# A change to a kernel

A Trainium2 kernel in Tile for eight cores. Each change is traced through the code before it is run; then its result is given, and at the end why.

## The inputs

From the reference program:

~~~python
D_MODEL = 2048
BATCH = 1
SEQ = 512
DEPTH = 1
D_MIX = D_MODEL
D_A = D_MIX // 2
D_B = D_MIX - D_A
N_HEADS_A = 8
HD_A = D_A // N_HEADS_A
N_GROUPS_B = 8
CHUNK = 128
CONV_W = 3
EMB_DIM = 33
N_BANDS = (EMB_DIM - 1) // 2
FILTER_ORDER = 64
DECAY_TARGET = 1e-2
FAST_DECAY_PCT = 0.3
SLOW_DECAY_PCT = 1.5
D_FF = 5504
D_IN = 2 * D_A + 3 * D_B
EPS = 1e-6
kernel_name = "hybrid_sgu_hyena_convglu_encoder"
_first_inputs = setup_float32
_narrow_inputs = setup_float32
~~~

The reference program's inputs, by name, type and shape, before any split over the cores:

~~~text
x: bfloat16 [1, 512, 2048]
norm1_g: bfloat16 [1, 2048]
w_in: bfloat16 [1, 2048, 5120]
sgu_norm_g: bfloat16 [1, 1024]
sgu_w: bfloat16 [1, 8, 128, 128]
sgu_b: bfloat16 [1, 8, 128]
hy_conv_w: bfloat16 [1, 3, 3072]
hy_conv_b: bfloat16 [1, 3072]
hy_f_w1: bfloat16 [1, 33, 64]
hy_f_b1: bfloat16 [1, 64]
hy_f_w2: bfloat16 [1, 64, 64]
hy_f_b2: bfloat16 [1, 64]
hy_f_w3: bfloat16 [1, 64, 64]
hy_f_b3: bfloat16 [1, 64]
hy_f_freq: bfloat16 [1, 64]
hy_f_wout: bfloat16 [1, 64, 2048]
hy_d_skip: bfloat16 [1, 1024]
outnorm_a_g: bfloat16 [1, 1024]
outnorm_b_g: bfloat16 [1, 1024]
w_out: bfloat16 [1, 2048, 2048]
norm2_g: bfloat16 [1, 2048]
ffn_w_up: bfloat16 [1, 2048, 11008]
ffn_dw_w: bfloat16 [1, 3, 5504]
ffn_dw_b: bfloat16 [1, 5504]
ffn_w_down: bfloat16 [1, 5504, 2048]
final_g: bfloat16 [2048]
~~~

## The kernel

This version passes the check below.

~~~python
import math
import numpy as np
import concourse.bass as bass
from concourse import mybir
F32 = mybir.dt.float32
BF = mybir.dt.bfloat16
ALU = mybir.AluOpType
ACT = mybir.ActivationFunctionType
AX = mybir.AxisListType
ALL = ("core_a", "core_b", "hbm")
GROUPS = [list(range(8))]
L = 512
D = 2048
DB = 1024
FF = 688
EPS = 1e-6
SPLIT = 254
def input_shard_spec():
    return {
        "sgu_norm_g": (None, ALL),
        "sgu_w": (None, ALL, None, None),
        "sgu_b": (None, ALL, None),
        "hy_d_skip": (None, ALL),
        "outnorm_a_g": (None, ALL),
        "outnorm_b_g": (None, ALL),
        "w_out": (None, None, ALL),
        "norm2_g": (None, ALL),
        "ffn_dw_w": (None, None, ALL),
        "ffn_dw_b": (None, ALL),
        "ffn_w_down": (None, ALL, None),
        "final_g": (ALL,),
    }
def _tables():
    f32 = np.float32
    t = np.linspace(0.0, 1.0, L, dtype=f32)[:, None]
    w = (f32(2.0 * math.pi / L) * np.arange(L, dtype=f32))[:, None]
    f = np.linspace(1e-4, 15, 16, dtype=f32)[None]
    z = np.concatenate([t, np.cos(f * w), -np.sin(f * w)], axis=-1).astype(f32)
    hi, lo = math.log(1e-2) / 0.3, math.log(1e-2) / 1.5
    deltas = np.abs(np.linspace(lo, hi, DB, dtype=f32))
    win = np.exp(-t * deltas[None]).astype(f32)
    winb = win.copy()
    winb[0] = 0.0
    window = np.stack([win.reshape(L, 8, 128), winb.reshape(L, 8, 128)], axis=2)
    n = np.arange(L, dtype=np.float64) + 0.5
    th = 2.0 * np.pi * np.outer(n, n) / 1024.0
    half = (np.pi * n / 1024.0).reshape(4, 128).T
    rot = np.concatenate([np.cos(half), np.sin(half), -np.sin(half)], axis=1).astype(f32)
    bf = mybir.dt.np(BF) if hasattr(mybir.dt, "np") else None
    if bf is None:
        import ml_dtypes
        bf = ml_dtypes.bfloat16
    return dict(
        zT=np.ascontiguousarray(np.concatenate([z.T, np.ones((1, L), f32)], axis=0)),
        window=window.astype(bf),
        ctab=np.cos(th).astype(bf),
        stab=np.sin(th).astype(bf),
        rot=np.ascontiguousarray(rot),
        ident=np.eye(128).astype(bf),
    )
def kernel(tc, ins, outs):
    from contextlib import ExitStack
    with ExitStack() as st:
        _body(tc, ins, outs, st)
def _body(tc, ins, outs, st):
    nc = tc.nc
    V, S, G, T, SP = nc.vector, nc.scalar, nc.gpsimd, nc.tensor, nc.sync
    tb = {k: nc.inline_tensor(v, name="tb_" + k) for k, v in _tables().items()}
    SYNC = mybir.DependencyInfo(mybir.DependencyClass.Sync, mybir.DependencyReason.DATA)
    keep = st.enter_context(tc.sbuf_pool(name="keep", bufs=1))
    ps = st.enter_context(tc.psum_pool(name="ps", bufs=8))
    def bank(dt=F32):
        return ps.tile([128, 512 if dt == F32 else 1024], dt, name="bank", tag="b")
    def sb(shape, dt, name, **kw):
        return keep.tile(shape, dt, name=name, **kw)
    def after(inst, dep):
        tc.add_manual_dep(inst.ins, dep.ins.name, SYNC, reason="pace")
    YA_t = sb([128, 4160], BF, "YA")
    YB_t = [sb([128, 2048], BF, f"YB{h}") for h in range(2)]
    X2_t = [sb([128, 8, 2, 260], BF, f"X2_{h}") for h in range(2)]
    def r8(ap):
        return ap.rearrange("p (r f) -> p r f", r=8)
    YA = r8(YA_t[:])
    YB = [r8(t[:]) for t in YB_t]
    OD = [r8(YA_t[:, 0:2048]), r8(YA_t[:, 2048:4096]), YB[0]]
    OD3 = [r8(YB_t[1][:, 0:1024]), r8(YB_t[1][:, 1024:2048])]
    FG = [X2_t[i // 2][:, :, i % 2, 0:258] for i in range(4)]
    ZS = sb([128, 8, 4], F32, "ZS")
    YSB = [sb([128, 8, 2], F32, f"YSB{h}") for h in range(2)]
    shared = [YA_t, *YB_t, *X2_t, ZS, *YSB]
    cc = st.enter_context(
        tc.collective(replica_groups=GROUPS, shared_outs=[t[:] for t in shared], sems=20)
    )
    sem_i = iter(cc.sems)
    st.enter_context(tc.manual_schedule())
    def allgather(dst, src):
        sem = next(sem_i)
        inc = cc.remote_dma_broadcast_einops(dst, src, remote_sem=sem, repeat="R p f -> S p R f")
        cc.wait_inc(sem, inc, acquire=[dst])
    def alltoall(dst, src):
        sem = next(sem_i)
        inc = cc.remote_dma_broadcast_einops(dst, src, remote_sem=sem, rearrange="R p S f -> S p R f")
        cc.wait_inc(sem, inc, acquire=[dst])
    x = ins["x"][0]
    xv = x.rearrange("(c p) d -> p c d", p=128)
    wi = ins["w_in"][0].rearrange("(k p) n -> p k n", p=128)
    wu = ins["ffn_w_up"][0].rearrange("(k p) n -> p k n", p=128)
    rowsG = sb([16, 128], BF, "rowsG")
    wf = sb([65, 3, 64], BF, "wf")
    frB = sb([65, 64], BF, "frB")
    zT = sb([34, 512], F32, "zT", tag="zT")
    ident = sb([128, 128], BF, "ident")
    xq = [sb([128, 4, 512], BF, f"xq{q}", tag=f"xq{q}") for q in range(4)]
    SP.dma_start(out=ident[:], in_=tb["ident"][:, :])
    SP.dma_start(out=xq[0][:], in_=xv[:, :, 0:512])
    SP.dma_start(out=rowsG[:], in_=ins["norm1_g"][0].rearrange("(k c) -> k c", c=128))
    SP.dma_start(out=xq[1][:], in_=xv[:, :, 512:1024])
    SP.dma_start(out=zT[:], in_=tb["zT"][:, :])
    SP.dma_start(out=xq[2][:], in_=xv[:, :, 1024:1536])
    wsrc = sb([128, 512], BF, "wsrc")
    V.memset(wsrc[:], 0.5)
    one = sb([128, 1], F32, "one")
    V.memset(one[:], 0.0)
    S.activation(one[:], one[:], ACT.Sin)
    hT = [sb([65, 512], F32, f"mlp_h{i}", tag=f"mlp_h{i}") for i in range(2)]
    for t in hT:
        V.memset(t[64:65, :], 1.0)
    G.dma_start(out=frB[:], in_=ins["hy_f_freq"][0].partition_broadcast(65))
    G.dma_start(out=wf[0:33, 0, :], in_=ins["hy_f_w1"][0])
    G.dma_start(out=wf[33:34, 0, :], in_=ins["hy_f_b1"][:, :])
    G.dma_start(out=wf[0:64, 1, :], in_=ins["hy_f_w2"][0])
    G.dma_start(out=wf[64:65, 1, :], in_=ins["hy_f_b2"][:, :])
    G.dma_start(out=wf[0:64, 2, :], in_=ins["hy_f_w3"][0])
    G.dma_start(out=wf[64:65, 2, :], in_=ins["hy_f_b3"][:, :])
    def warm(n, w=512):
        p = bank()
        for i in range(n):
            T.matmul(p[:, 0:w], lhsT=wsrc[:, 0:128], rhs=wsrc[:, 0:w], start=True, stop=True)
    pid = SP.partition_id()
    w5 = {}
    last = []
    def ld(out, in_, dep=2, extra=None):
        i = SP.dma_start(out=out, in_=in_)
        if dep and len(last) >= dep:
            after(i, last[-dep])
        if extra is not None:
            after(i, extra)
        last.append(i)
        return i
    def load_w(nm, blk, dep=2):
        t = sb([128, 16, 128], BF, "w_" + nm, tag="w_" + nm)
        src = wi[:, :, bass.ds(pid * 128 + blk * 1024, 128)]
        ld(t[:, 0:8, :], src[:, 0:8, :], dep)
        ld(t[:, 8:16, :], src[:, 8:16, :], dep)
        w5[nm] = t
    load_w("av", 1, 0)
    ld(xq[3][:], xv[:, :, 1536:2048], 0)
    load_w("v", 4, 0)
    hw = sb([64, 2, 128], BF, "hw")
    wo_f = ins["hy_f_wout"][0].rearrange("k (s n) -> k s n", s=2)
    ld(hw[:], wo_f[:, :, bass.ds(pid * 128, 128)], 0)
    win = sb([128, 4, 256], BF, "win", tag="win")
    ld(
        win[:],
        tb["window"].rearrange("(a p) r s c -> p a (r s c)", p=128)[:, :, bass.ds(pid * 256, 256)],
        0,
    )
    rowsC = sb([4, 3, 128], BF, "rowsC")
    ld(
        rowsC[0:3, :, :],
        ins["hy_conv_w"][0].rearrange("k (s n) -> k s n", s=3)[:, :, bass.ds(pid * 128, 128)],
        0,
    )
    ld(
        rowsC[3:4, :, :],
        ins["hy_conv_b"].rearrange("k (s n) -> k s n", s=3)[:, :, bass.ds(pid * 128, 128)],
        0,
    )
    load_w("x1", 3, 0)
    ctab = sb([128, 4, 512], BF, "ctab", tag="ctab")
    stab = sb([128, 4, 512], BF, "stab", tag="stab")
    ld(ctab[:], tb["ctab"].rearrange("(a p) f -> p a f", p=128), 3)
    ld(stab[:], tb["stab"].rearrange("(a p) f -> p a f", p=128), 3)
    load_w("au", 0)
    load_w("x0", 2)
    xown = sb([128, 4, 256], BF, "xown")
    ld(xown[:], xv[:, :, bass.ds(pid * 256, 256)])
    wo = sb([128, 16, 256], BF, "wo", tag="wo")
    wo_src = ins["w_out"][0].rearrange("(k p) n -> p k n", p=128)
    ld(wo[:, 0:8, :], wo_src[:, 0:8, :])
    ld(wo[:, 8:16, :], wo_src[:, 8:16, :])
    CUTS = ((0, 256), (256, 512), (512, 688))
    wg = sb([128, 16, FF], BF, "wg")
    def load_wg(i, extra=None):
        a, b = CUTS[i]
        for k in (0, 8):
            ld(wg[:, k : k + 8, a:b], wu[:, k : k + 8, bass.ds(pid * FF + a, b - a)], 2, extra)
    load_wg(0)
    ones_b = sb([128, 128], BF, "ones_b")
    G.memset(ones_b[:], 1.0)
    ones_f = sb([128, 128], F32, "ones_f")
    G.memset(ones_f[:], 1.0)
    mhalf = sb([128, 8], F32, "mhalf")
    G.memset(mhalf[:], -0.5)
    rowsB = sb([6, 128], BF, "rowsB")
    G.dma_start(out=rowsB[0:2, :], in_=ins["norm2_g"][0].rearrange("(k c) -> k c", c=128))
    for i, nm in enumerate(["sgu_norm_g", "hy_d_skip", "outnorm_a_g", "outnorm_b_g"]):
        G.dma_start(out=rowsB[2 + i : 3 + i, :], in_=ins[nm][:, :])
    rowsD = sb([4, FF], BF, "rowsD")
    G.dma_start(out=rowsD[0:3, :], in_=ins["ffn_dw_w"][0])
    G.dma_start(out=rowsD[3:4, :], in_=ins["ffn_dw_b"][:, :])
    sgw = sb([128, 128], BF, "sgw")
    G.dma_start(out=sgw[:], in_=ins["sgu_w"][0, 0])
    sgb = sb([128, 128], BF, "sgb")
    G.dma_start(out=sgb[:], in_=ins["sgu_b"][0, 0].partition_broadcast(128))
    rot = sb([128, 12], F32, "rot")
    G.dma_start(out=rot[:], in_=tb["rot"][:, :])
    gfin = sb([128, 256], BF, "gfin")
    G.dma_start(out=gfin[:], in_=ins["final_g"][:].partition_broadcast(128))
    def rsqrt_cols(src, scale, n, name):
        m = sb([128, n], F32, name + "_m")
        V.tensor_scalar(m[:], src, scale, EPS, ALU.mult, ALU.add)
        r = sb([128, n], F32, name)
        G.tensor_tensor(r[:], m[:], mhalf[:, 0:n], ALU.pow)
        return r
    def stat_cols(src, n, scale, name):
        s = sb([128, n], F32, name + "_t")
        V.tensor_reduce(s[:], src.rearrange("p r c -> p c r"), AX.X, ALU.add)
        return rsqrt_cols(s[:], scale, n, name)
    def spread_diag(cols, n, name):
        dg = sb([128, n, 128], F32, name + "_d", tag="dg")
        for c in range(n):
            V.tensor_scalar(dg[:, c, :], ident[:], cols[:, c : c + 1], None, ALU.mult)
        return dg
    def spread_mm(dg, n, name):
        p = bank()
        for c in range(n):
            T.matmul(p[:, c * 128 : (c + 1) * 128], lhsT=ones_f[:], rhs=dg[:, c, :], start=True, stop=True)
        out = sb([128, n * 128], F32, name)
        S.copy(out[:], p[:, 0 : n * 128])
        return out
    warm(8)
    pA = bank(BF)
    T.transpose(pA[:, 0:16], rowsG[:], ident[0:16, 0:16])
    colA = sb([128, 16], F32, "colA")
    V.tensor_copy(colA[:], pA[:, 0:16])
    xT = sb([128, 16, 512], BF, "xT", tag="xT")
    ssx = sb([128, 4, 4], F32, "ssx")
    def x_in(q):
        for kk in range(4):
            p = bank(BF)
            for c in range(4):
                T.transpose(p[:, c * 128 : (c + 1) * 128], xq[q][:, c, kk * 128 : (kk + 1) * 128], ident[:])
            k = q * 4 + kk
            V.tensor_scalar(xT[:, k, :], p[:, 0:512], colA[:, k : k + 1], None, ALU.mult)
        for c in range(4):
            if c == 3 and q == 3:
                jv = sb([128, 512], BF, "junkv", tag="junkv")
                V.scalar_tensor_tensor(
                    jv[:], xq[q][:, c, :], 1.0, xq[q][:, c, :], ALU.mult, ALU.mult, accum_out=ssx[:, c, q : q + 1]
                )
            else:
                junk = sb([128, 512], BF, "junk", tag="junk")
                S.activation(junk[:], xq[q][:, c, :], ACT.Square, accum_out=ssx[:, c, q : q + 1])
    fw = sb([65, 3, 64], F32, "fw")
    MAGIC = 12582912.0
    h3 = sb([64, 512], BF, "mlp_h2")
    mlp_in = [zT, hT[0], hT[1]]
    mlp_out = [hT[0], hT[1], h3]
    def mlp_prep(i):
        n = 34 if i == 0 else 65
        V.scalar_tensor_tensor(
            fw[0:n, i, :], wf[0:n, i, :], 1.0 / (2.0 * math.pi), frB[0:n, :], ALU.mult, ALU.mult
        )
    def mlp(i):
        n = 34 if i == 0 else 65
        p = bank()
        T.matmul(p[0:64, :], lhsT=fw[0:n, i, :], rhs=mlp_in[i][0:n, :], start=True, stop=True)
        kk = sb([64, 512], F32, "mlp_k", tag="mlp_k")
        V.tensor_scalar(kk[:], p[0:64, :], MAGIC, MAGIC, ALU.add, ALU.subtract)
        u = sb([64, 512], F32, "mlp_u", tag="mlp_u")
        V.tensor_tensor(u[:], p[0:64, :], kk[:], ALU.subtract)
        S.activation(mlp_out[i][0:64, :], u[:], ACT.Sin, scale=2.0 * math.pi * (1.0 - 2e-7))
    pav = [bank() for _ in range(4)]
    def av(q):
        for c in range(4):
            for k in range(4 * q, 4 * q + 4):
                T.matmul(
                    pav[c][:, 0:128],
                    lhsT=xT[:, k, c * 128 : (c + 1) * 128],
                    rhs=w5["av"][:, k, :],
                    start=k == 0,
                    stop=k == 15,
                )
    x_in(0)
    x_in(1)
    warm(2)
    x_in(2)
    mlp_prep(0)
    warm(1)
    mlp(0)
    av(0)
    av(1)
    mlp_prep(1)
    mlp_prep(2)
    x_in(3)
    mlp(1)
    av(2)
    av(3)
    p_v = bank()
    def chan_part(p, nm, ks):
        for k in ks:
            T.matmul(p[:], lhsT=w5[nm][:, k, :], rhs=xT[:, k, :], start=k == 0, stop=k == 15)
    chan_part(p_v, "v", range(0, 4))
    ssx1 = sb([128, 4], F32, "ssx1")
    V.tensor_reduce(ssx1[:], ssx[:], AX.X, ALU.add)
    r1 = rsqrt_cols(ssx1[:], 1.0 / D, 4, "r1")
    mlp(2)
    dg1 = spread_diag(r1, 4, "R1")
    chan_part(p_v, "v", range(4, 10))
    R1 = spread_mm(dg1, 4, "R1")
    pB = bank(BF)
    T.transpose(pB[:, 0:6], rowsB[:], ident[0:6, 0:6])
    for s in range(3):
        T.transpose(pB[:, 8 + 4 * s : 12 + 4 * s], rowsC[:, s, :], ident[0:4, 0:4])
    for i in range(6):
        w = 128 if i < 5 else 48
        T.transpose(pB[0:w, 24 + 4 * i : 28 + 4 * i], rowsD[:, i * 128 : i * 128 + w], ident[0:4, 0:4])
    T.transpose(pB[:, 128:256], sgw[:], ident[:])
    colB = sb([128, 48], F32, "colB")
    V.tensor_copy(colB[:, 0:6], pB[:, 0:6])
    V.tensor_copy(colB[:, 8:20], pB[:, 8:20])
    V.tensor_copy(colB[:, 24:44], pB[:, 24:44])
    V.tensor_copy(colB[0:48, 44:48], pB[0:48, 44:48])
    sgT = sb([128, 128], BF, "sgT")
    V.tensor_copy(sgT[:], pB[:, 128:256])
    g2c, sgn_g, dsk, oga, ogb = colB[:, 0:2], colB[:, 2:3], colB[:, 3:4], colB[:, 4:5], colB[:, 5:6]
    def cw(s, k):
        return colB[:, 8 + 4 * s + k : 9 + 4 * s + k]
    def dw(i, k, w=128):
        return colB[0:w, 24 + 4 * i + k : 25 + 4 * i + k]
    chan_part(p_v, "v", range(10, 16))
    gv = sb([128, 4, 128], F32, "gv", tag="gv")
    zss = sb([128, 4], F32, "zss")
    for c in range(4):
        S.activation(gv[:, c, :], pav[c][:, 0:128], ACT.Gelu, scale=r1[:, c : c + 1])
    for c in range(4):
        j2 = sb([128, 128], F32, "j2", tag="j2")
        S.activation(j2[:], gv[:, c, :], ACT.Square, accum_out=zss[:, c : c + 1])
    allgather(ZS[:], zss[:])
    hfb = sb([128, 4, 256], F32, "hfb", tag="xq0")
    hab = sb([128, 4, 256], BF, "hab", tag="hab")
    AB = sb([128, 4, 256], BF, "AB", tag="AB")
    def conv_ops(s, pre, o, t0, t1, slot):
        a = sb([128, 512], F32, "cva", tag=slot)
        V.tensor_scalar(a[:, t0:t1], pre[:, 1 + t0 : 1 + t1], cw(s, 1), cw(s, 3), ALU.mult, ALU.add)
        V.scalar_tensor_tensor(a[:, t0:t1], pre[:, t0:t1], cw(s, 0), a[:, t0:t1], ALU.mult, ALU.add)
        V.scalar_tensor_tensor(o[:, t0:t1], pre[:, 2 + t0 : 2 + t1], cw(s, 2), a[:, t0:t1], ALU.mult, ALU.add)
    def pre_tile(nm):
        pre = sb([128, 514], BF, "pre_" + nm, tag="pre_" + nm)
        V.memset(pre[:, 0:1], 0.0)
        V.memset(pre[:, 513:514], 0.0)
        return pre
    pre_v, pre_x1, pre_x0 = pre_tile("v"), pre_tile("x1"), pre_tile("x0")
    bv = sb([128, 512], BF, "bv")
    bx1 = sb([128, 512], BF, "bx1")
    bx0 = sb([128, 512], F32, "bx0")
    for c in range(4):
        p = bank()
        T.matmul(
            p[:, 0:256],
            lhsT=h3[:, c * 128 : (c + 1) * 128],
            rhs=hw[:].rearrange("k s n -> k (s n)"),
            start=True,
            stop=True,
        )
        V.tensor_tensor(hfb[:, c, :], p[:, 0:256], win[:, c, :], ALU.mult)
        S.activation(hab[:, c, :], hfb[:, c, :], ACT.Abs)
    G.tensor_tensor(AB[:, :, 0:128], hfb[:, :, 0:128], hfb[:, :, 128:256], ALU.add)
    G.tensor_tensor(AB[:, :, 128:256], hfb[:, :, 0:128], hfb[:, :, 128:256], ALU.subtract)
    V.tensor_tensor(pre_v[:, 1:513], p_v[:], R1[:], ALU.mult)
    conv_ops(2, pre_v, bv, 0, 512, "cva0")
    p_x1 = bank()
    chan_part(p_x1, "x1", range(16))
    V.tensor_tensor(pre_x1[:, 1:513], p_x1[:], R1[:], ALU.mult)
    conv_ops(1, pre_x1, bx1, 0, 512, "cva1")
    u = sb([128, 512], BF, "u", tag="u")
    V.tensor_tensor(u[:], bv[:], bx1[:], ALU.mult)
    pl = bank()
    for c in range(4):
        for s in range(2):
            T.matmul(
                pl[:, 0:1],
                lhsT=hab[:, c, s * 128 : (s + 1) * 128],
                rhs=ones_b[:, 0:1],
                start=c == 0 and s == 0,
                stop=c == 3 and s == 1,
            )
    il1 = sb([128, 1], F32, "il1")
    KCS = sb([128, 4, 2, 128], F32, "KCS", tag="xq3")
    KSC = sb([128, 4, 2, 128], F32, "KSC", tag="xq1")
    def kspec(f):
        p = bank()
        for j, tab in enumerate((ctab, stab)):
            for c in range(4):
                T.matmul(
                    p[:, j * 256 : (j + 1) * 256],
                    lhsT=tab[:, c, f * 128 : (f + 1) * 128],
                    rhs=AB[:, c, :],
                    start=c == 0,
                    stop=c == 3,
                )
        cs, sn, nsn = rot[:, f : f + 1], rot[:, 4 + f : 5 + f], rot[:, 8 + f : 9 + f]
        tk = sb([128, 2, 128], F32, "tk", tag=f"tk{f % 2}")
        S.activation(tk[:, 0, :], p[:, 0:128], ACT.Copy, scale=cs)
        S.activation(tk[:, 1, :], p[:, 128:256], ACT.Copy, scale=nsn)
        V.scalar_tensor_tensor(KCS[:, f, 0, :], p[:, 256:384], sn, tk[:, 0, :], ALU.mult, ALU.add)
        V.scalar_tensor_tensor(KCS[:, f, 1, :], p[:, 384:512], cs, tk[:, 1, :], ALU.mult, ALU.add)
        G.tensor_copy(KSC[:, f, 0, :], KCS[:, f, 1, :])
        G.tensor_copy(KSC[:, f, 1, :], KCS[:, f, 0, :])
    for f in range(2):
        kspec(f)
    zs1 = sb([128, 4], F32, "zs1")
    V.tensor_reduce(zs1[:], ZS[:].rearrange("p r c -> p c r"), AX.X, ALU.add)
    rv = rsqrt_cols(zs1[:], 1.0 / DB, 4, "rv")
    zv = sb([128, 4, 128], BF, "zv", tag="zv")
    V.tensor_tensor(zv[:], gv[:], rv[:].unsqueeze(2).broadcast_to([128, 4, 128]), ALU.mult)
    kspec(2)
    pu = bank(BF)
    for c in range(4):
        T.transpose(pu[:, c * 128 : (c + 1) * 128], u[:, c * 128 : (c + 1) * 128], ident[:])
    un = sb([128, 4, 128], BF, "un", tag="un")
    S.copy(un[:], pu[:, 0:512])
    kspec(3)
    V.tensor_scalar(il1[:], pl[:, 0:1], EPS, 512.0, ALU.add, ALU.mult)
    V.reciprocal(il1[:], il1[:])
    ud = sb([128, 512], F32, "ud", tag="ud")
    G.tensor_scalar(ud[:], u[:], dsk, None, ALU.mult)
    p_au = bank()
    chan_part(p_au, "au", range(12))
    psg = bank()
    for c in range(4):
        T.matmul(psg[:, c * 128 : (c + 1) * 128], lhsT=zv[:, c, :], rhs=sgT[:], start=True, stop=True)
    chan_part(p_au, "au", range(12, 16))
    sp_ = sb([128, 512], F32, "sp_", tag="mlp_h1")
    V.scalar_tensor_tensor(
        sp_[:].rearrange("p (c i) -> p c i", c=4),
        psg[:].rearrange("p (c i) -> p c i", c=4),
        sgn_g,
        sgb[:].unsqueeze(1).broadcast_to([128, 4, 128]),
        ALU.mult,
        ALU.add,
    )
    tu = sb([128, 512], F32, "tu", tag="mlp_u")
    V.tensor_tensor(tu[:], p_au[:], R1[:], ALU.mult)
    zu = sb([128, 512], F32, "zu", tag="mlp_h0")
    S.activation(zu[:], tu[:], ACT.Gelu)
    ya = sb([128, 512], F32, "ya", tag="zT")
    V.tensor_tensor(ya[:], sp_[:], zu[:], ALU.mult)
    yas = sb([128, 520], BF, "yas", tag="yas")
    sqa = sb([128, 512], BF, "sqa", tag="sqa")
    S.activation(sqa[:], ya[:], ACT.Square)
    S.activation(yas[:, 0:512], ya[:], ACT.Copy, scale=oga)
    pf = []
    for g in range(2):
        p = bank()
        q = bank()
        for ff in range(2):
            f = 2 * g + ff
            for j, tab in enumerate((ctab, stab)):
                for c in range(4):
                    T.matmul(
                        p[:, (2 * ff + j) * 128 : (2 * ff + j + 1) * 128],
                        lhsT=tab[:, c, f * 128 : (f + 1) * 128],
                        rhs=un[:, c, :],
                        start=c == 0,
                        stop=c == 3,
                    )
        pf.append(p)
        if g == 0:
            psa = q
    p_x0 = bank()
    def x0_part(ks, a, b):
        for k in ks:
            T.matmul(p_x0[:, a:b], lhsT=w5["x0"][:, k, :], rhs=xT[:, k, a:b], start=k == 0, stop=k == 15)
    x0_part(range(8), 0, 258)
    for c in range(4):
        T.matmul(psa[:, c : c + 1], lhsT=sqa[:, c * 128 : (c + 1) * 128], rhs=ones_b[:, 0:1], start=True, stop=True)
    S.copy(yas[:, 512:520].bitcast(F32), psa[:, 0:4])
    allgather(r8(YA_t[:].bitcast(F32)), yas[:].bitcast(F32))
    x0_part(range(8, 16), 0, 258)
    p_x0b = bank()
    for k in range(16):
        T.matmul(p_x0b[:, 0:254], lhsT=w5["x0"][:, k, :], rhs=xT[:, k, 258:512], start=k == 0, stop=k == 15)
    YC = sb([128, 4, 128], BF, "YC")
    YS = sb([128, 4, 128], BF, "YS")
    prod = sb([128, 2, 2, 2, 128], F32, "prod", tag="xq2")
    for g in range(2):
        v2 = pf[g][:].rearrange("p (f j c) -> p f j c", f=2, j=2)
        V.tensor_tensor(prod[:, 0], v2, KCS[:, 2 * g : 2 * g + 2], ALU.mult)
        V.tensor_tensor(prod[:, 1], v2, KSC[:, 2 * g : 2 * g + 2], ALU.mult)
        V.tensor_tensor(YC[:, 2 * g : 2 * g + 2, :], prod[:, 0, :, 0, :], prod[:, 0, :, 1, :], ALU.subtract)
        V.tensor_tensor(YS[:, 2 * g : 2 * g + 2, :], prod[:, 1, :, 0, :], prod[:, 1, :, 1, :], ALU.add)
    pst = bank()
    def stat_b(h):
        for c in range(2):
            T.matmul(
                pst[:, 2 * h + c : 2 * h + c + 1],
                lhsT=sqb[h][:, c * 128 : (c + 1) * 128],
                rhs=ones_b[:, 0:1],
                start=True,
                stop=True,
            )
        s = sb([128, 2], F32, f"sb_ss{h}")
        S.copy(s[:], pst[:, 2 * h : 2 * h + 2])
        allgather(YSB[h][:], s[:])
    def pa_mm(c):
        p = bank()
        for k in range(8):
            T.matmul(p[:, 0:256], lhsT=YA[:, k, c * 128 : (c + 1) * 128], rhs=wo[:, k, :], start=k == 0, stop=k == 7)
        return p
    def conv_b(t0, t1, slot):
        a = sb([128, 512], F32, "cva", tag=slot)
        S.activation(a[:, t0:t1], pre_x0[:, 1 + t0 : 1 + t1], ACT.Identity, scale=cw(0, 1), bias=cw(0, 3))
        V.scalar_tensor_tensor(a[:, t0:t1], pre_x0[:, t0:t1], cw(0, 0), a[:, t0:t1], ALU.mult, ALU.add)
        V.scalar_tensor_tensor(bx0[:, t0:t1], pre_x0[:, 2 + t0 : 2 + t1], cw(0, 2), a[:, t0:t1], ALU.mult, ALU.add)
    pinv = [bank(), bank()]
    yb = sb([128, 512], F32, "yb", tag="mlp_u")
    tyb = sb([128, 512], F32, "tyb", tag="mlp_k")
    sqb = [sb([128, 256], BF, f"sqb{h}") for h in range(2)]
    V.tensor_tensor(pre_x0[:, 1:259], p_x0[:, 0:258], R1[:, 0:258], ALU.mult)
    conv_b(0, 256, "cva0")
    V.tensor_tensor(pre_x0[:, 259:513], p_x0b[:, 0:254], R1[:, 258:512], ALU.mult)
    cvb = sb([128, 512], F32, "cva", tag="cva1")
    S.activation(cvb[:, 256:512], pre_x0[:, 257:513], ACT.Identity, scale=cw(0, 1), bias=cw(0, 3))
    pa = []
    for h in range(2):
        sl = slice(h * 256, (h + 1) * 256)
        i = 0
        for f in range(4):
            for lhs, tab in ((YC, ctab), (YS, stab)):
                T.matmul(pinv[h][:, 0:256], lhsT=lhs[:, f, :], rhs=tab[:, f, sl], start=i == 0, stop=i == 7)
                i += 1
        if h == 1:
            pa.append(pa_mm(0))
            stat_b(0)
            pa.append(pa_mm(1))
            pa.append(pa_mm(2))
            V.scalar_tensor_tensor(
                cvb[:, 256:512], pre_x0[:, 256:512], cw(0, 0), cvb[:, 256:512], ALU.mult, ALU.add
            )
            ra = stat_cols(YA[:, :, 512:520].bitcast(F32), 4, 1.0 / DB, "ra")
            V.scalar_tensor_tensor(
                bx0[:, 256:512], pre_x0[:, 258:514], cw(0, 2), cvb[:, 256:512], ALU.mult, ALU.add
            )
        V.scalar_tensor_tensor(tyb[:, sl], pinv[h][:, 0:256], il1[:], ud[:, sl], ALU.mult, ALU.add)
        V.tensor_tensor(yb[:, sl], tyb[:, sl], bx0[:, sl], ALU.mult)
        S.activation(sqb[h][:], yb[:, sl], ACT.Square)
        ybs = sb([128, 256], BF, f"ybs{h}")
        V.tensor_scalar(ybs[:], yb[:, sl], ogb, None, ALU.mult)
        allgather(YB[h], ybs[:])
    stat_b(1)
    x2f = sb([128, 4, 256], F32, "x2f")
    xa = sb([128, 4, 256], F32, "xa")
    def pa_ev(c, p):
        V.scalar_tensor_tensor(xa[:, c, :], p[:, 0:256], ra[:, c : c + 1], xown[:, c, :], ALU.mult, ALU.add)
    R2 = []
    xs = [sb([128, 258], BF, f"xs{c}") for c in range(4)]
    first_pb = []
    rb = [None, None]
    pb = {}
    def pb_mm(c, ks):
        h, c2 = c // 2, c % 2
        if c not in pb:
            pb[c] = bank()
        for k in ks:
            i = T.matmul(
                pb[c][:, 0:256],
                lhsT=YB[h][:, k, c2 * 128 : (c2 + 1) * 128],
                rhs=wo[:, 8 + k, :],
                start=k == 0,
                stop=k == 7,
            )
            if k == 0 and c2 == 0:
                first_pb.append(i)
    xb_t = {}
    def pb_xb(c):
        h, c2 = c // 2, c % 2
        xb = sb([128, 256], BF, "xb", tag=f"xb{c2}")
        V.scalar_tensor_tensor(xb[:], pb[c][:, 0:256], rb[h][:, c2 : c2 + 1], xa[:, c, :], ALU.mult, ALU.add)
        xb_t[c] = xb
    def pb_t(c):
        h, c2 = c // 2, c % 2
        xb = xb_t[c]
        pt = bank(BF)
        for j in range(2):
            T.transpose(pt[:, j * 128 : (j + 1) * 128], xb[:, j * 128 : (j + 1) * 128], ident[:])
        jx = sb([128, 256], BF, "jx", tag="jx")
        S.activation(jx[:], xb[:], ACT.Square, accum_out=xs[c][:, 256:258].bitcast(F32))
        V.tensor_scalar(xs[c][:, 0:128], pt[:, 0:128], g2c[:, 0:1], None, ALU.mult)
        V.tensor_scalar(xs[c][:, 128:256], pt[:, 128:256], g2c[:, 1:2], None, ALU.mult)
        allgather(X2_t[h][:, :, c2, 0:258].bitcast(F32), xs[c][:].bitcast(F32))
    def x2_keep(c):
        h, c2 = c // 2, c % 2
        V.scalar_tensor_tensor(
            x2f[:, c, :], pb[c][:, 0:256], rb[h][:, c2 : c2 + 1], xa[:, c, :], ALU.mult, ALU.add
        )
    for c in (0, 1):
        pa_ev(c, pa[c])
    rb[0] = stat_cols(YSB[0][:], 2, 1.0 / DB, "rb0")
    pb_mm(0, range(8))
    pb_xb(0)
    pb_mm(1, range(4))
    pb_t(0)
    pb_mm(1, range(4, 8))
    pb_xb(1)
    pa.append(pa_mm(3))
    pb_t(1)
    pa_ev(2, pa[2])
    pa_ev(3, pa[3])
    rb[1] = stat_cols(YSB[1][:], 2, 1.0 / DB, "rb1")
    pb_mm(2, range(8))
    pb_xb(2)
    pb_mm(3, range(8))
    pb_xb(3)
    load_wg(1)
    load_wg(2)
    WVT = ("av", "v", "x1", "au", "x0")
    wvt = [sb([128, 3, FF], BF, f"wv{i}", tag="w_" + WVT[i]) for i in range(5)]
    wvl = sb([128, 1, FF], BF, "wvl", tag="win")
    def load_wv(i, extra):
        ld(wvt[i][:], wu[:, 3 * i : 3 * i + 3, bass.ds(pid * FF + 5504, FF)], 2, extra)
    def wv(k, cols):
        return wvt[k // 3][:, k % 3, cols] if k < 15 else wvl[:, 0, cols]
    gh = sb([128, 12, 514], BF, "gh", tag="xT")
    gpre, hid = gh[:, 0:6, :], gh[:, 6:12, 0:512]
    G.memset(gh[:, 0:6, 0:1], 0.0)
    G.memset(gh[:, 0:6, 513:514], 0.0)
    wr = sb([128, 16, 112], BF, "wr")
    r2 = [None, None]
    R2 = [None, None]
    def r2_prep(h):
        r2[h] = stat_cols(
            X2_t[h][:, :, :, 256:258].bitcast(F32).rearrange("p r c o -> p r (c o)"), 2, 1.0 / D, f"r2_{h}"
        )
        return spread_diag(r2[h], 2, f"R2_{h}")
    first_up = []
    def up(h, wf, cols, m):
        p = bank()
        for k in range(16):
            r, j = k // 2, k % 2
            T.matmul(
                p[0:m, 0:256].rearrange("p (c t) -> p c t", c=2),
                lhsT=wf(k, cols),
                rhs=X2_t[h][:, r, :, j * 128 : (j + 1) * 128],
                start=k == 0,
                stop=k == 15,
            )
        return p
    def up_half(p, c2, wf, cols):
        for k in range(16):
            r, j = k // 2, k % 2
            i = T.matmul(
                p[:, c2 * 128 : (c2 + 1) * 128],
                lhsT=wf(k, cols),
                rhs=X2_t[0][:, r, c2, j * 128 : (j + 1) * 128],
                start=k == 0,
                stop=k == 15,
            )
            if not first_up:
                first_up.append(i)
    def wgf(k, cols):
        return wg[:, k, cols]
    def wrf(k, cols):
        return wr[:, k, cols]
    def g_conv(i, t0, t1):
        w = 128 if i < 5 else 48
        n = t1 - t0
        ca = sb([128, 258], F32, "ca", tag=("pre_v", "pre_x1")[i % 2])
        S.activation(ca[0:w, 0:n], gpre[0:w, i, t0 + 1 : t1 + 1], ACT.Copy, scale=dw(i, 1, w))
        V.scalar_tensor_tensor(ca[0:w, 0:n], gpre[0:w, i, t0:t1], dw(i, 0, w), ca[0:w, 0:n], ALU.mult, ALU.add)
        V.scalar_tensor_tensor(
            ca[0:w, 0:n], gpre[0:w, i, t0 + 2 : t1 + 2], dw(i, 2, w), ca[0:w, 0:n], ALU.mult, ALU.add
        )
        S.activation(hid[0:w, i, t0:t1], ca[0:w, 0:n], ACT.Gelu, bias=dw(i, 3, w))
    def g_post(h, i, p):
        V.tensor_tensor(gpre[:, i, 1 + h * 256 : 257 + h * 256], p[:, 0:256], R2[h][:, :], ALU.mult)
        g_conv(i, *((0, SPLIT) if h == 0 else (SPLIT, 512)))
    def gt(h, i):
        return up(h, wgf, slice(i * 128, (i + 1) * 128), 128)
    def up_both(wf_, cols, m):
        p = bank()
        for h in range(2):
            for k in range(16):
                r, j = k // 2, k % 2
                T.matmul(
                    p[0:m, h * 256 : (h + 1) * 256].rearrange("p (c t) -> p c t", c=2),
                    lhsT=wf_(k, cols),
                    rhs=X2_t[h][:, r, :, j * 128 : (j + 1) * 128],
                    start=k == 0,
                    stop=k == 15,
                )
        return p
    def vt(i):
        p = up_both(wv, slice(i * 128, (i + 1) * 128), 128)
        V.tensor_tensor(hid[:, i, :], p[:], hid[:, i, :], ALU.mult)
    g0, g1 = bank(), bank()
    up_half(g0, 0, wgf, slice(0, 128))
    pb_t(2)
    up_half(g1, 0, wgf, slice(128, 256))
    pb_t(3)
    dgA = r2_prep(0)
    up_half(g0, 1, wgf, slice(0, 128))
    up_half(g1, 1, wgf, slice(128, 256))
    R2[0] = spread_mm(dgA, 2, "R2_0")
    for i in range(5):
        load_wv(i, first_up[0])
    ld(wvl[:], wu[:, 15:16, bass.ds(pid * FF + 5504, FF)], 2)
    wd = []
    for i, tg in enumerate(("ctab", "stab", "xq0", "xq1", "xq2", "xq3")):
        t = sb([128, D], BF, f"wd{i}", tag=tg)
        w = 128 if i < 5 else 48
        ld(t[0:w, :], ins["ffn_w_down"][0, i * 128 : i * 128 + w, :], 2)
        wd.append(t)
    x2_keep(0)
    x2_keep(1)
    g_post(0, 0, g0)
    g_post(0, 1, g1)
    x2_keep(2)
    x2_keep(3)
    g2 = gt(0, 2)
    dgB = r2_prep(1)
    g_post(0, 2, g2)
    g_post(0, 3, gt(0, 3))
    g4 = gt(0, 4)
    R2[1] = spread_mm(dgB, 2, "R2_1")
    g_post(0, 4, g4)
    for i in range(5):
        g_post(1, i, gt(1, i))
    G.memset(wr[:, :, 48:64], 0.0)
    G.tensor_copy(wr[:, :, 0:48], wg[:, :, 640:688])
    for i in range(5):
        G.tensor_copy(wr[:, 3 * i : 3 * i + 3, 64:112], wvt[i][:, :, 640:688])
    G.tensor_copy(wr[:, 15:16, 64:112], wvl[:, :, 640:688])
    for i in range(3):
        vt(i)
    pr = up_both(wrf, slice(0, 112), 112)
    for h in range(2):
        sl = slice(h * 256, (h + 1) * 256)
        V.tensor_tensor(gpre[0:48, 5, 1 + h * 256 : 257 + h * 256], pr[0:48, sl], R2[h][0:48, :], ALU.mult)
    g_conv(5, 0, 256)
    g_conv(5, 256, 512)
    V.tensor_tensor(hid[0:48, 5, :], pr[64:112, :], hid[0:48, 5, :], ALU.mult)
    for i in (3, 4):
        vt(i)
    os_all = sb([128, 2, 8, 256], BF, "os", tag="wo")
    os_t = [os_all[:, i] for i in range(2)]
    KORD = (0, 1, 2, 5, 3, 4)
    def down_mm(c):
        pd = [bank() for _ in range(4)]
        for i in KORD:
            w = 128 if i < 5 else 48
            for n in range(4):
                T.matmul(
                    pd[n][:],
                    lhsT=hid[0:w, i, c * 128 : (c + 1) * 128],
                    rhs=wd[i][0:w, n * 512 : (n + 1) * 512],
                    start=i == KORD[0],
                    stop=i == KORD[-1],
                )
        return pd
    def down_out(c, pd):
        os_ = os_t[c % 2]
        for n in range(4):
            dst = os_[:, 2 * n : 2 * n + 2, :].rearrange("p a b -> p (a b)")
            if n % 2 == 0:
                S.copy(dst, pd[n][:])
            else:
                V.tensor_copy(dst, pd[n][:])
        alltoall(OD[c], os_)
    def down_half(s):
        pd = [bank() for _ in range(2)]
        for i in KORD:
            w = 128 if i < 5 else 48
            wr_ = wd[i][0:w, :].rearrange("p (r s c) -> p r s c", r=8, s=2)
            for n in range(2):
                T.matmul(
                    pd[n][:].rearrange("p (r c) -> p r c", r=4),
                    lhsT=hid[0:w, i, 384:512],
                    rhs=wr_[:, 4 * n : 4 * n + 4, s, :],
                    start=i == KORD[0],
                    stop=i == KORD[-1],
                )
        return pd
    def half_out(s, pd):
        os_ = sb([128, 8, 128], BF, f"os3{s}", tag=("w_x1", "w_au")[s])
        o = os_[:].rearrange("p r c -> p (r c)")
        S.copy(o[:, 0:512], pd[0][:])
        V.tensor_copy(o[:, 512:1024], pd[1][:])
        alltoall(OD3[s], os_[:])
    def fin_tail(c, src):
        x3 = sb([128, 256], F32, "x3", tag=("pre_x0", "yas")[c % 2])
        V.scalar_tensor_tensor(x3[:], src, r2[c // 2][:, c % 2 : c % 2 + 1], x2f[:, c, :], ALU.mult, ALU.add)
        fs = sb([128, 258], BF, "fs", tag=f"fs{c % 2}")
        jf = sb([128, 256], BF, "jx", tag="jx")
        S.activation(jf[:], x3[:], ACT.Square, accum_out=fs[:, 256:258].bitcast(F32))
        V.tensor_tensor(fs[:, 0:256], x3[:], gfin[:], ALU.mult)
        allgather(FG[c].bitcast(F32), fs[:].bitcast(F32))
    def fin_sum_v(c):
        sv = sb([128, 256], F32, "sv", tag="ud")
        V.tensor_reduce(sv[:], OD[c].rearrange("p r f -> p f r"), AX.X, ALU.add)
        fin_tail(c, sv[:])
    x33 = sb([128, 256], F32, "x33", tag="pre_x0")
    fs3 = sb([128, 260], BF, "fs3", tag="yas")
    def half_fin(s):
        sl = slice(s * 128, (s + 1) * 128)
        p = bank()
        for r in range(8):
            T.matmul(p[:, 0:128], lhsT=ident[:], rhs=OD3[s][:, r, :], start=r == 0, stop=r == 7)
        V.scalar_tensor_tensor(x33[:, sl], p[:, 0:128], r2[1][:, 1:2], x2f[:, 3, sl], ALU.mult, ALU.add)
        jf = sb([128, 256], BF, "jx", tag="jx")
        S.activation(jf[:, 0:128], x33[:, sl], ACT.Square, accum_out=fs3[:, 256 + 2 * s : 258 + 2 * s].bitcast(F32))
        V.tensor_tensor(fs3[:, sl], x33[:, sl], gfin[:, sl], ALU.mult)
        dst = X2_t[1][:, :, 1, :]
        if s == 0:
            allgather(dst[:, :, 0:128], fs3[:, 0:128])
        else:
            allgather(dst[:, :, 128:260].bitcast(F32), fs3[:, 128:260].bitcast(F32))
    ot_t = [sb([128, 8, 256], BF, f"ot{i}", tag="w_" + WVT[i]) for i in range(2)]
    def fin_out(c):
        ot = ot_t[c % 2]
        fg = X2_t[c // 2][:, :, c % 2, :]
        s3 = sb([128, 1], F32, f"s3_{c}")
        if c < 3:
            V.tensor_reduce(s3[:], fg[:, :, 256:258].bitcast(F32).rearrange("p r c -> p c r"), AX.X, ALU.add)
        else:
            V.tensor_reduce(s3[:], fg[:, :, 256:260].bitcast(F32), AX.XY, ALU.add)
        r3 = rsqrt_cols(s3[:], 1.0 / D, 1, f"r3_{c}")
        o = outs[0][0, c * 128 : (c + 1) * 128, :]
        if c < 3:
            V.tensor_scalar(ot[:, 0:5, :], fg[:, 0:5, 0:256], r3[:], None, ALU.mult)
            S.activation(ot[:, 5:8, :], fg[:, 5:8, 0:256], ACT.Copy, scale=r3[:])
            SP.dma_start(out=o, in_=ot[:].rearrange("p a b -> p (a b)"))
        else:
            V.tensor_scalar(ot[:, 0:3, :], fg[:, 0:3, 0:256], r3[:], None, ALU.mult)
            S.activation(ot[:, 5:8, :], fg[:, 5:8, 0:256], ACT.Copy, scale=r3[:])
            SP.dma_start(out=o[:, 0:768], in_=ot[:, 0:3, :].rearrange("p a b -> p (a b)"))
            V.tensor_scalar(ot[:, 3:5, :], fg[:, 3:5, 0:256], r3[:], None, ALU.mult)
            SP.dma_start(out=o[:, 768:2048], in_=ot[:, 3:8, :].rearrange("p a b -> p (a b)"))
    pd = down_mm(0)
    down_out(0, pd)
    pd = down_mm(1)
    fin_sum_v(0)
    down_out(1, pd)
    pd = down_mm(2)
    fin_out(0)
    fin_sum_v(1)
    down_out(2, pd)
    pd = down_half(0)
    half_out(0, pd)
    pd = down_half(1)
    fin_out(1)
    fin_sum_v(2)
    half_out(1, pd)
    half_fin(0)
    half_fin(1)
    fin_out(2)
    fin_out(3)
~~~

## The check

Each version is built for the chip and then run in the instruction-level simulator with its race detector on. The run must end, and the outputs must be finite and agree with the reference within bounds. A version can fail by a data race, a semaphore race, a deadlock, NaN or inf, wrong values, a read of memory that it has not written, or a refusal by the build. The simulator fills memory that was never written with NaN and refuses most reads of bytes that still belong to an earlier tile. Tile gives a tile its slot at its first write; tiles of one tag take their slots in the order in which the code first writes them, while other ready work may be reordered; a deadlock over slots is found when the kernel is built. The race detector takes semaphore waits and drains, with what follows from them, as order. Queue order serves between TensorE's matmuls and transposes, except in the row-tile case below; on another engine it does not order a compute instruction's write after an earlier compute instruction's read, whatever the distance. It also counts as data races, when nothing orders them, two engines on one PSUM bank and 32-partition quadrant, reads included; two matmuls from different row tiles of one tiling mode into one bank and quadrant; and two Pool instructions in which different Q7 cores both read or both write the same 16 partitions, the cores being counted from each operand's start partition. A wait on an engine's compute instruction covers its earlier compute instructions. Most reads of SBUF or PSUM bytes last written under another tensor's name are refused, padding included.

## Change 1, to the kernel above

~~~diff
--- before.py
+++ after.py
@@ -44,8 +44,7 @@
     window = np.stack([win.reshape(L, 8, 128), winb.reshape(L, 8, 128)], axis=2)
     n = np.arange(L, dtype=np.float64) + 0.5
     th = 2.0 * np.pi * np.outer(n, n) / 1024.0
-    half = (np.pi * n / 1024.0).reshape(4, 128).T
-    rot = np.concatenate([np.cos(half), np.sin(half), -np.sin(half)], axis=1).astype(f32)
+    ph = 2.0 * np.pi * np.outer(np.arange(L, dtype=np.float64), n) / 1024.0
     bf = mybir.dt.np(BF) if hasattr(mybir.dt, "np") else None
     if bf is None:
         import ml_dtypes
@@ -55,7 +54,7 @@
         window=window.astype(bf),
         ctab=np.cos(th).astype(bf),
         stab=np.sin(th).astype(bf),
-        rot=np.ascontiguousarray(rot),
+        ktab=np.stack([np.cos(ph), np.sin(ph)]).astype(bf),
         ident=np.eye(128).astype(bf),
     )
 def kernel(tc, ins, outs):
@@ -177,6 +176,9 @@
         0,
     )
     load_w("x1", 3, 0)
+    ktab = sb([128, 2, 4, 512], BF, "ktab", tag="wo")
+    for j in range(2):
+        ld(ktab[:, j], tb["ktab"][j].rearrange("(a p) f -> p a f", p=128), 3)
     ctab = sb([128, 4, 512], BF, "ctab", tag="ctab")
     stab = sb([128, 4, 512], BF, "stab", tag="stab")
     ld(ctab[:], tb["ctab"].rearrange("(a p) f -> p a f", p=128), 3)
@@ -185,17 +187,13 @@
     load_w("x0", 2)
     xown = sb([128, 4, 256], BF, "xown")
     ld(xown[:], xv[:, :, bass.ds(pid * 256, 256)])
-    wo = sb([128, 16, 256], BF, "wo", tag="wo")
     wo_src = ins["w_out"][0].rearrange("(k p) n -> p k n", p=128)
-    ld(wo[:, 0:8, :], wo_src[:, 0:8, :])
-    ld(wo[:, 8:16, :], wo_src[:, 8:16, :])
     CUTS = ((0, 256), (256, 512), (512, 688))
     wg = sb([128, 16, FF], BF, "wg")
     def load_wg(i, extra=None):
         a, b = CUTS[i]
         for k in (0, 8):
             ld(wg[:, k : k + 8, a:b], wu[:, k : k + 8, bass.ds(pid * FF + a, b - a)], 2, extra)
-    load_wg(0)
     ones_b = sb([128, 128], BF, "ones_b")
     G.memset(ones_b[:], 1.0)
     ones_f = sb([128, 128], F32, "ones_f")
@@ -213,8 +211,6 @@
     G.dma_start(out=sgw[:], in_=ins["sgu_w"][0, 0])
     sgb = sb([128, 128], BF, "sgb")
     G.dma_start(out=sgb[:], in_=ins["sgu_b"][0, 0].partition_broadcast(128))
-    rot = sb([128, 12], F32, "rot")
-    G.dma_start(out=rot[:], in_=tb["rot"][:, :])
     gfin = sb([128, 256], BF, "gfin")
     G.dma_start(out=gfin[:], in_=ins["final_g"][:].partition_broadcast(128))
     def rsqrt_cols(src, scale, n, name):
@@ -295,10 +291,10 @@
     x_in(0)
     x_in(1)
     warm(2)
+    mlp_prep(0)
     x_in(2)
-    mlp_prep(0)
-    warm(1)
     mlp(0)
+    warm(2)
     av(0)
     av(1)
     mlp_prep(1)
@@ -399,45 +395,43 @@
     il1 = sb([128, 1], F32, "il1")
     KCS = sb([128, 4, 2, 128], F32, "KCS", tag="xq3")
     KSC = sb([128, 4, 2, 128], F32, "KSC", tag="xq1")
-    def kspec(f):
-        p = bank()
-        for j, tab in enumerate((ctab, stab)):
-            for c in range(4):
-                T.matmul(
-                    p[:, j * 256 : (j + 1) * 256],
-                    lhsT=tab[:, c, f * 128 : (f + 1) * 128],
-                    rhs=AB[:, c, :],
-                    start=c == 0,
-                    stop=c == 3,
-                )
-        cs, sn, nsn = rot[:, f : f + 1], rot[:, 4 + f : 5 + f], rot[:, 8 + f : 9 + f]
-        tk = sb([128, 2, 128], F32, "tk", tag=f"tk{f % 2}")
-        S.activation(tk[:, 0, :], p[:, 0:128], ACT.Copy, scale=cs)
-        S.activation(tk[:, 1, :], p[:, 128:256], ACT.Copy, scale=nsn)
-        V.scalar_tensor_tensor(KCS[:, f, 0, :], p[:, 256:384], sn, tk[:, 0, :], ALU.mult, ALU.add)
-        V.scalar_tensor_tensor(KCS[:, f, 1, :], p[:, 384:512], cs, tk[:, 1, :], ALU.mult, ALU.add)
-        G.tensor_copy(KSC[:, f, 0, :], KCS[:, f, 1, :])
-        G.tensor_copy(KSC[:, f, 1, :], KCS[:, f, 0, :])
-    for f in range(2):
-        kspec(f)
+    def kspec(g):
+        p = bank()
+        for ff in range(2):
+            f = 2 * g + ff
+            for j in range(2):
+                for c in range(4):
+                    T.matmul(
+                        p[:, (2 * ff + j) * 128 : (2 * ff + j + 1) * 128],
+                        lhsT=ktab[:, j, c, f * 128 : (f + 1) * 128],
+                        rhs=AB[:, c, j * 128 : (j + 1) * 128],
+                        start=c == 0,
+                        stop=c == 3,
+                    )
+        k = KCS[:, 2 * g : 2 * g + 2]
+        S.copy(k.rearrange("p f j c -> p (f j c)"), p[:])
+        G.tensor_copy(KSC[:, 2 * g : 2 * g + 2, 0, :], k[:, :, 1, :])
+        G.tensor_copy(KSC[:, 2 * g : 2 * g + 2, 1, :], k[:, :, 0, :])
+    kspec(0)
+    kspec(1)
+    wo = sb([128, 16, 256], BF, "wo", tag="wo")
     zs1 = sb([128, 4], F32, "zs1")
     V.tensor_reduce(zs1[:], ZS[:].rearrange("p r c -> p c r"), AX.X, ALU.add)
     rv = rsqrt_cols(zs1[:], 1.0 / DB, 4, "rv")
     zv = sb([128, 4, 128], BF, "zv", tag="zv")
     V.tensor_tensor(zv[:], gv[:], rv[:].unsqueeze(2).broadcast_to([128, 4, 128]), ALU.mult)
-    kspec(2)
+    p_au = bank()
+    chan_part(p_au, "au", range(4))
     pu = bank(BF)
     for c in range(4):
         T.transpose(pu[:, c * 128 : (c + 1) * 128], u[:, c * 128 : (c + 1) * 128], ident[:])
     un = sb([128, 4, 128], BF, "un", tag="un")
     S.copy(un[:], pu[:, 0:512])
-    kspec(3)
     V.tensor_scalar(il1[:], pl[:, 0:1], EPS, 512.0, ALU.add, ALU.mult)
     V.reciprocal(il1[:], il1[:])
     ud = sb([128, 512], F32, "ud", tag="ud")
     G.tensor_scalar(ud[:], u[:], dsk, None, ALU.mult)
-    p_au = bank()
-    chan_part(p_au, "au", range(12))
+    chan_part(p_au, "au", range(4, 12))
     psg = bank()
     for c in range(4):
         T.matmul(psg[:, c * 128 : (c + 1) * 128], lhsT=zv[:, c, :], rhs=sgT[:], start=True, stop=True)
@@ -623,7 +617,10 @@
     pb_xb(2)
     pb_mm(3, range(8))
     pb_xb(3)
+    load_wg(0)
     load_wg(1)
+    ld(wo[:, 0:8, :], wo_src[:, 0:8, :])
+    ld(wo[:, 8:16, :], wo_src[:, 8:16, :])
     load_wg(2)
     WVT = ("av", "v", "x1", "au", "x0")
     wvt = [sb([128, 3, FF], BF, f"wv{i}", tag="w_" + WVT[i]) for i in range(5)]
@@ -772,11 +769,7 @@
     def down_out(c, pd):
         os_ = os_t[c % 2]
         for n in range(4):
-            dst = os_[:, 2 * n : 2 * n + 2, :].rearrange("p a b -> p (a b)")
-            if n % 2 == 0:
-                S.copy(dst, pd[n][:])
-            else:
-                V.tensor_copy(dst, pd[n][:])
+            S.copy(os_[:, 2 * n : 2 * n + 2, :].rearrange("p a b -> p (a b)"), pd[n][:])
         alltoall(OD[c], os_)
     def down_half(s):
         pd = [bank() for _ in range(2)]
@@ -810,13 +803,16 @@
         sv = sb([128, 256], F32, "sv", tag="ud")
         V.tensor_reduce(sv[:], OD[c].rearrange("p r f -> p f r"), AX.X, ALU.add)
         fin_tail(c, sv[:])
+    def sum_mm(src, n):
+        p = bank()
+        for r in range(8):
+            T.matmul(p[:, 0:n], lhsT=ident[:], rhs=src[:, r, :], start=r == 0, stop=r == 7)
+        return p
     x33 = sb([128, 256], F32, "x33", tag="pre_x0")
     fs3 = sb([128, 260], BF, "fs3", tag="yas")
     def half_fin(s):
         sl = slice(s * 128, (s + 1) * 128)
-        p = bank()
-        for r in range(8):
-            T.matmul(p[:, 0:128], lhsT=ident[:], rhs=OD3[s][:, r, :], start=r == 0, stop=r == 7)
+        p = sum_mm(OD3[s], 128)
         V.scalar_tensor_tensor(x33[:, sl], p[:, 0:128], r2[1][:, 1:2], x2f[:, 3, sl], ALU.mult, ALU.add)
         jf = sb([128, 256], BF, "jx", tag="jx")
         S.activation(jf[:, 0:128], x33[:, sl], ACT.Square, accum_out=fs3[:, 256 + 2 * s : 258 + 2 * s].bitcast(F32))
@@ -827,15 +823,19 @@
         else:
             allgather(dst[:, :, 128:260].bitcast(F32), fs3[:, 128:260].bitcast(F32))
     ot_t = [sb([128, 8, 256], BF, f"ot{i}", tag="w_" + WVT[i]) for i in range(2)]
-    def fin_out(c):
-        ot = ot_t[c % 2]
+    r3s = {}
+    def fin_stat(c):
         fg = X2_t[c // 2][:, :, c % 2, :]
         s3 = sb([128, 1], F32, f"s3_{c}")
         if c < 3:
             V.tensor_reduce(s3[:], fg[:, :, 256:258].bitcast(F32).rearrange("p r c -> p c r"), AX.X, ALU.add)
         else:
             V.tensor_reduce(s3[:], fg[:, :, 256:260].bitcast(F32), AX.XY, ALU.add)
-        r3 = rsqrt_cols(s3[:], 1.0 / D, 1, f"r3_{c}")
+        r3s[c] = rsqrt_cols(s3[:], 1.0 / D, 1, f"r3_{c}")
+    def fin_out(c):
+        ot = ot_t[c % 2]
+        fg = X2_t[c // 2][:, :, c % 2, :]
+        r3 = r3s[c]
         o = outs[0][0, c * 128 : (c + 1) * 128, :]
         if c < 3:
             V.tensor_scalar(ot[:, 0:5, :], fg[:, 0:5, 0:256], r3[:], None, ALU.mult)
@@ -847,22 +847,27 @@
             SP.dma_start(out=o[:, 0:768], in_=ot[:, 0:3, :].rearrange("p a b -> p (a b)"))
             V.tensor_scalar(ot[:, 3:5, :], fg[:, 3:5, 0:256], r3[:], None, ALU.mult)
             SP.dma_start(out=o[:, 768:2048], in_=ot[:, 3:8, :].rearrange("p a b -> p (a b)"))
-    pd = down_mm(0)
-    down_out(0, pd)
-    pd = down_mm(1)
+    pd0 = down_mm(0)
+    down_out(0, pd0)
+    pd1 = down_mm(1)
     fin_sum_v(0)
-    down_out(1, pd)
-    pd = down_mm(2)
+    down_out(1, pd1)
+    pd2 = down_mm(2)
+    fin_stat(0)
     fin_out(0)
     fin_sum_v(1)
-    down_out(2, pd)
-    pd = down_half(0)
-    half_out(0, pd)
-    pd = down_half(1)
+    down_out(2, pd2)
+    pd3 = down_half(0)
+    half_out(0, pd3)
+    pd4 = down_half(1)
+    p2 = sum_mm(OD[2], 256)
+    fin_stat(1)
+    half_out(1, pd4)
+    fin_tail(2, p2[:, 0:256])
     fin_out(1)
-    fin_sum_v(2)
-    half_out(1, pd)
     half_fin(0)
     half_fin(1)
+    fin_stat(2)
     fin_out(2)
+    fin_stat(3)
     fin_out(3)
~~~

### Trace

1. The diff, in order.
- `_tables`: `half`/`rot` removed, `ph` and `ktab` [2,512,512] bf16 added.
- Loads: `ktab` SBUF tile [128,2,4,512] BF, tag `"wo"`, two `ld` with dep 3. The early `wo` tile, its two `ld` calls and the early `load_wg(0)` removed.
- `rot` tile and its Pool DMA removed.
- `mlp_prep(0)` moved before `x_in(2)`; the warm matmuls changed.
- `kspec` rewritten over pairs of f, with one PSUM bank per pair. `wo = sb(...)` now after `kspec(1)`; `p_au` opened earlier.
- After `pb_xb(3)`: `load_wg(0)`, then `load_wg(1)`, then the two `ld(wo...)`, then `load_wg(2)`.
- `down_out`: all copies on ScalarE. `sum_mm` helper; `fin_stat` split from `fin_out`; tail reordered, block 2 summed on TensorE.

2. Table algebra. Previously th = 2π(n+½)(m+½)/1024 and half = π(m+½)/1024, so th − half = 2πn(m+½)/1024 = ph. The old KCS[:, f, 0] was cs·(C·A) + sn·(S·A) = cos(th − half)·A, with A the sum in `AB[:, :, 0:128]`. The old KCS[:, f, 1] was cs·(S·B) − sn·(C·B) = sin(th − half)·B. In the new loop j=0 pairs cos(ph) with `AB[:, c, 0:128]` and j=1 pairs sin(ph) with `AB[:, c, 128:256]`. These are the same quantities, with rows n as the contraction and columns m as output partitions.

3. New `kspec` layout. For g=0, f=0, j=0 the columns are 0:128; j=1 gives 128:256; f=1 gives 256:384 and 384:512. The full bank is written, then `S.copy(k.rearrange("p f j c -> p (f j c)"), p[:])`. KCS[:, 0:2] is contiguous, 512 fp32, and the order (f, j, c) agrees. For g=1 the slice is 2:4. Do four groups in one bank disturb each other? Each group finishes its four matmuls before the next starts. The PSUM page of the Trainium skill says `first_mm` clears bits, not data, so finished columns keep their values. KSC is made by Pool from SBUF, both halves swapped; no PSUM operand reaches Pool.

4. Slot of tag `"wo"`. `ktab` takes 2·4·512·2 = 8192 bytes per partition; `wo` 16·256·2 = 8192; `os_all` 2·8·256·2 = 8192. One slot, tenants in the order ktab, wo, os. The last reader of `ktab` is `kspec(1)`, before any listed access of `wo`. So the tag by itself closes no cycle between ktab and wo. The loads of `ktab` wait only on earlier entries of `last`.

5. Who writes `wo`, and when? The old lines were `ld(wo[:, 0:8, :], wo_src[:, 0:8, :])` and the 8:16 half, right after `xown`. They are gone there. The only writes left sit after `pb_xb(3)`:
   `load_wg(0)`, `load_wg(1)`, `ld(wo[:, 0:8, :], ...)`, `ld(wo[:, 8:16, :], ...)`.
   The readers come from `pa_mm`: `rhs=wo[:, k, :]` for k 0..7, and `pb_mm`: `rhs=wo[:, 8 + k, :]`.

6. Are those readers only definitions at that point, with calls later? In the `for h in range(2)` inverse loop, at h=1, the code executes `pa.append(pa_mm(0))`, then `pa_mm(1)` and `pa_mm(2)`. After the loop come `pb_mm(0, range(8))`, `pb_mm(1, range(4))`, `pb_mm(1, range(4, 8))`, `pa.append(pa_mm(3))`, `pb_mm(2, range(8))` and `pb_mm(3, range(8))`. All precede `pb_xb(3)`, hence precede the `ld(wo...)` lines. No call of `pa_mm` or `pb_mm` follows the loads. So every read of `wo` is traced before its first write.

7. Could the load be hoisted by a dependency? Dependencies come from access history in code order: the first matmul on `wo` finds no earlier writer of that tile, so it gets no wait on the DMA; the later DMA instead has to stay behind those reads. Nothing in `ld` reverses this: for the `wo` loads `after` only points to earlier `ld` entries. The reads of `wo[:, 0, :]` in `pa_mm(0)` therefore touch a tile without data. A tile gets its slot at its first write, and the only bytes in that slot at that time are those last written as `ktab`, under another name. On every schedule this read is not of written `wo` data.

8. The remaining places, briefly. `wg`: first read is `up_half(g0, 0, wgf, slice(0, 128))`, after `load_wg(0)`, which covers columns 0:256; later columns come from `load_wg(1)` and `load_wg(2)`, all before the first `up_half`. Closed.

9. `mlp_prep(0)` earlier: it reads `wf[0:34, 0]` and `frB`, both written by Pool DMAs in the preamble, so it is ordered by their completion. Closed.

10. Banks. `p_au` opens before `pu`; held with it are `pl`, until `il1`, and later `psg`. `pav` was released by the Gelu reads, and `p_v`, `p_x1` by the R1 multiplies. That is under eight. In the tail, `pd3` 2, `pd4` 2 and `p2` 1 follow `pd2` 4, whose evacuation is issued in `down_out(2, pd2)` before `down_half(0)`. No cycle is seen.

11. Tail. `sum_mm(OD[2], 256)` reads `YB[0]`, filled by the all-to-all of `down_out(2, pd2)`, acquired by `wait_inc`. `fin_tail(2, p2[:, 0:256])` has a single PSUM tensor input, legal for VectorE. Each `fin_stat(c)` precedes `fin_out(c)`, so `r3s[c]` exists. Removing VectorE from `down_out` leaves no two engines on those banks beyond the ordered matmul to copy.

12. Weighing. The spectrum rewrite, the slot sizes and the tail hold. The read of `wo` by `pa_mm(0)` before any write of `wo` is certain. How the failure is named depends on where it is caught: a read of unwritten or foreign bytes is the plain description, while a build-time stop over a tile without a slot is a lesser possibility. The forecast is a failure by a read of memory not written under that name.

Verdict before the run: it reads memory that it has not written, or goes out of bounds (chance of passing: 3 in 100).

### Result

The version read memory that it had not written, or went out of bounds.

~~~text
concourse.bass_interp.WorkerFailure: Worker process crashed during simulation: 1 (exit code 1), 2 (exit code 1), 5 (exit code 1), 7 (exit code 1)
Worker 1 raised RuntimeError: Attempt to read data for sbuf tensor wo_627 (id: 103) accessed memory that's potentially conflicting with
- ktab_163 (line 74, id: 33)
(The other workers' errors are in this exception's `raised`, and on stderr.)
~~~

## Trying a fix

Steps 5 to 7 of the trace found this fault. The message's `wo_627` is the `wo` that `pa_mm` reads unloaded, and `ktab_163`, the conflicting tile, is the earlier tenant of tag `"wo"`. A repair can load both halves of `wo` after `kspec(1)` and before `pa_mm(0)`.

~~~diff
--- before.py
+++ after.py
@@ -416,4 +416,6 @@
     kspec(1)
     wo = sb([128, 16, 256], BF, "wo", tag="wo")
+    ld(wo[:, 0:8, :], wo_src[:, 0:8, :])
+    ld(wo[:, 8:16, :], wo_src[:, 8:16, :])
     zs1 = sb([128, 4], F32, "zs1")
     V.tensor_reduce(zs1[:], ZS[:].rearrange("p r c -> p c r"), AX.X, ALU.add)
@@ -620,6 +622,4 @@
     load_wg(0)
     load_wg(1)
-    ld(wo[:, 0:8, :], wo_src[:, 0:8, :])
-    ld(wo[:, 8:16, :], wo_src[:, 8:16, :])
     load_wg(2)
     WVT = ("av", "v", "x1", "au", "x0")
~~~

Both halves of `wo` are now written before any `pa_mm` or `pb_mm` reads them, and the writes wait for the matmuls of `kspec(1)`, the last readers of `ktab`. The SP queue stalls there, but every load those matmuls need is issued earlier, so no cycle closes. No tile, semaphore or bank is added. What remains is a second fault hidden in the reordered tail or in the table accuracy; neither shows in the code, so a pass is likely. Chance of passing: 90 in 100.

The patched version passed the check.

The run confirms that both `ld(wo...)` halves, issued before `pa_mm(0)`, cure the unwritten read, and that the new `kspec`, the bank use and the tail pass in the simulator; the patched version was not run on a chip. The early place of the `wo` load on the SP queue is given up no further than the shared slot demands: it still follows `kspec(1)`. `load_wg(0)` stays late, as the change had it. No other place to mend shows.

## Why change 1 failed

The deciding rule comes from the check's statement: most reads of SBUF or PSUM bytes last written under another tensor's name are refused. Tile takes dependencies from accesses in code order, so a read that precedes every write of its tile has no load to wait for. Before the change, the two `ld(wo...)` calls right after `xown` came before every read of `wo` in `pa_mm` and `pb_mm`.

A chip would be harmed as well: by the code, the output projection would multiply by table values, not `w_out`. Not run.

The trace in hindsight. Steps 5 to 7 decided it: they list the writes of `wo`, place every `pa_mm` and `pb_mm` call before them, and identify the bytes as `ktab`.

Step 10 leaves one sum unsaid: `pd2` 4, `pd3` 2, `pd4` 2 and `p2` 1 make nine, one more than the eight banks, so `p2` needs a bank that an earlier tile has released, and the copies that free `pd2` are issued before it in `down_out(2, pd2)`. No cycle follows.

The patched version keeps the new `kspec`, banks and tail, so its pass settles the doubts of steps 2 to 4 and 9 to 11 in the simulator. It also keeps the `load_wg` calls where the change put them, so the pass bears out step 8 too.

To carry over. When a tile's load is moved, list every call that reads the tile in code order and check that the load of the bytes it reads comes before it in the code. An earlier tenant of the tag changes what such a read finds: another tile's bytes in place of memory never written.
